# A change to a kernel

A Trainium2 kernel in Tile. Each change is traced through the code before it is run; then its result is given, and at the end why.

## The inputs

From the reference program:

~~~python
D_MODEL = 1024
BATCH = 1
SEQ = 1024
DEPTH = 1
ATT_HEADS = 16
ATT_KV_HEADS = 2
ATT_HEAD_DIM = 64
ATT_WIDTH = ATT_HEADS * ATT_HEAD_DIM
KV_WIDTH = ATT_KV_HEADS * ATT_HEAD_DIM
WINDOW = 128
ATT_BLOCK = 128
REL_BUCKETS = 32
REL_MAX_DIST = 128
SG_GROUPS = 8
SG_CHUNK = 128
SG_WIDTH = 1024
SG_GROUP_DIM = SG_WIDTH // SG_GROUPS
SSM_WIDTH = 2 * D_MODEL
SSM_HEAD_DIM = 64
SSM_HEADS = SSM_WIDTH // SSM_HEAD_DIM
SSM_GROUPS = 4
SSM_STATE = 128
SSM_CONV = 4
SSM_CHUNK = 128
SSM_CONV_DIM = SSM_WIDTH + 2 * SSM_GROUPS * SSM_STATE
N_BRANCHES = 3
IN_SIZES = (ATT_WIDTH, KV_WIDTH, KV_WIDTH, ATT_WIDTH,
            SG_WIDTH, SG_WIDTH, SG_WIDTH,
            SSM_WIDTH, SSM_CONV_DIM, SSM_HEADS,
            N_BRANCHES * D_MODEL)
IN_COLS = sum(IN_SIZES)
EPS = 1e-6
kernel_name = "hybrid_swa_sgu_ssd_gated_merge"
_first_inputs = setup_inputs
_narrow_inputs = setup_inputs
~~~

The reference program's inputs, by name, type and shape:

~~~text
x: float32 [1, 1024, 1024]
w_in: float32 [1, 1024, 13600]
norm_pre: float32 [1, 1024]
norm_post: float32 [1, 1024]
rel_bias: float32 [32, 16]
att_sinks: float32 [1, 16]
sg_ln_g: float32 [1, 1024]
sg_ln_b: float32 [1, 1024]
sg_w: float32 [1, 8, 128, 128]
sg_b: float32 [1, 8, 128]
ssm_conv_w: float32 [1, 4, 3072]
ssm_conv_b: float32 [1, 3072]
ssm_dt_bias: float32 [1, 32]
ssm_a_log: float32 [1, 32]
ssm_d: float32 [1, 32]
ssm_norm_g: float32 [1, 2048]
w_br_att: float32 [1, 1024, 1024]
w_br_sg: float32 [1, 1024, 1024]
w_br_ssm: float32 [1, 2048, 1024]
w_out: float32 [1, 1024, 1024]
~~~

## The kernel

This version passes the check below. Parts that the changes do not touch are left out, as marked.

~~~python
import math
from contextlib import ExitStack
import numpy as np
import concourse.bass as bass
import concourse.tile as tile
from concourse import mybir
from concourse.masks import make_identity
from concourse._compat import with_exitstack
F32 = mybir.dt.float32
F32R = mybir.dt.float32r
AF = mybir.ActivationFunctionType
ALU = mybir.AluOpType
AX = mybir.AxisListType
PSUM = bass.MemoryType.PSUM
DRAM = bass.MemoryType.DRAM
P = 128
S = 1024
D = 1024
NB = S // P
# ... lines 20 to 25 stand in the diff
               ("zs", 1024), ("zm", 2048), ("x", 2048), ("B", 512), ("C", 512), ("dt", 32),
               ("gate", 3072)):
    OFF[_n] = _o
    _o += _w
@with_exitstack
def hybrid_kernel(ctx, tc, t, out):
    nc = tc.nc
    V, A, G, T = nc.vector, nc.scalar, nc.gpsimd, nc.tensor
    ctx.enter_context(tc.manual_schedule(engines={mybir.EngineType.PE}))
    const = ctx.enter_context(tc.tile_pool(name="const", bufs=1))
    dram = ctx.enter_context(tc.tile_pool(name="dram", bufs=1, space=DRAM))
    wp = ctx.enter_context(tc.tile_pool(name="wp", bufs=1))
    ps_mm = ctx.enter_context(tc.tile_pool(name="ps_mm", bufs=3, space=PSUM))
    ps_tr = ctx.enter_context(tc.tile_pool(name="ps_tr", bufs=2, space=PSUM))
    ps_ac = ctx.enter_context(tc.tile_pool(name="ps_ac", bufs=3, space=PSUM))
    def psum(pool, tag):
        return pool.tile([P, 512], F32, name="ps_" + tag, tag=tag)
    ident = const.tile([P, P], F32, name="ident")
    make_identity(nc, ident)
# ... lines 45 to 54 stand in the diff
    def rsqrt(dst, src, scale):
        V.tensor_scalar(dst, src, scale, EPS, op0=ALU.mult, op1=ALU.add)
        G.tensor_tensor(dst, dst, mhalf, op=ALU.pow)
    def load_w(src, pool=wp, bufs=3, eng=V):
        n = src.shape[-1]
        raw = pool.tile([P, n], F32, name="raw", tag="raw", bufs=bufs)
        nc.sync.dma_start(out=raw, in_=src)
        hi = pool.tile([P, n], F32R, name="whi", tag="whi", bufs=bufs)
        lo = pool.tile([P, n], F32R, name="wlo", tag="wlo", bufs=bufs)
        A.copy(hi, raw)
        eng.tensor_tensor(lo, raw, hi.bitcast(F32), op=ALU.subtract)
        return hi, lo
    def ct_unit(src, rhs, evac, cuts=(KT,)):
        def run(ws):
            whi, wlo = ws[0]
            acc = {}
            for k1, half in [(k1, half) for k1 in cuts for half in range(2)]:
                k0 = ([0] + list(cuts))[list(cuts).index(k1)]
                if k0 == 0:
                    acc[half] = psum(ps_mm, "mm")
                ps = acc[half]
                for kt in range(k0, k1):
                    ks = slice(kt * P, (kt + 1) * P)
                    T.matmul(ps, lhsT=whi[:, ks], rhs=rhs(0, kt, half), start=kt == 0, stop=False)
                    T.matmul(ps, lhsT=whi[:, ks], rhs=rhs(1, kt, half), start=False, stop=False)
                    T.matmul(ps, lhsT=wlo[:, ks], rhs=rhs(0, kt, half), start=False, stop=kt == KT - 1)
                if k1 == KT:
                    evac(half, ps)
                yield 5.2 * (k1 - k0) / KT
        return [src], run
    def tc_unit(srcs, lhs, evac, n, mid=None, lead=False):
        def run(ws):
            per = KT // len(ws)
            acc = {}
            plan = [(tt, 0, KT) for tt in range(NB)]
            if lead:
                plan = [(tt, 0, KT - 1) for tt in range(3)] + [(tt, KT - 1, KT) for tt in range(3)] + plan[3:]
            for tt, k0, k1 in plan:
                if k0 == 0:
                    acc[tt] = psum(ps_mm, "mm")
                o = acc[tt][:, :n]
                for kt in range(k0, k1):
                    if mid is not None and kt == KT // 2:
                        mid(tt)
                    whi, wlo = ws[kt // per]
                    ks = slice((kt % per) * n, (kt % per) * n + n)
                    T.matmul(o, lhsT=lhs(0, kt, tt), rhs=whi[:, ks], start=kt == 0, stop=False)
                    T.matmul(o, lhsT=lhs(1, kt, tt), rhs=whi[:, ks], start=False, stop=False)
                    T.matmul(o, lhsT=lhs(0, kt, tt), rhs=wlo[:, ks], start=False, stop=kt == KT - 1)
                if k1 == KT:
                    evac(tt, o)
                yield 2.6 * (k1 - k0) / KT
        return srcs, run
    class Stream:
        def __init__(self):
            self.units, self.loaded, self.cur, self.debt = [], None, None, 0.0
        def add(self, *units):
            self.units.extend(units)
        def _load(self):
            srcs, run = self.units.pop(0)
            return run([load_w(s) for s in srcs])
        def _step(self):
            while True:
                if self.cur is None:
                    if self.loaded is None:
                        if not self.units:
                            return None
                        self.loaded = self._load()
                    self.cur, self.loaded = self.loaded, None
                if self.loaded is None and self.units:
                    self.loaded = self._load()
                c = next(self.cur, None)
                if c is not None:
                    return c
                self.cur = None
        def fill(self, us):
            self.debt += us
            while self.debt > 1.3:
                c = self._step()
                if c is None:
                    self.debt = 0.0
                    return
                self.debt -= c
        def drain(self):
            while self._step() is not None:
# ... lines 140 to 145 stand in the diff
    hp = ph1.enter_context(tc.tile_pool(name="hp", bufs=1, side="right"))
    hT = [hp.tile([P, KT, S], F32R, name=f"hT{i}") for i in range(2)]
    def h_ct(part, kt, half):
        return hT[part][:, kt, half * 512:(half + 1) * 512]
    def h_tc(part, kt, tt):
        return hT[part][:, kt, tt * P:(tt + 1) * P]
    def gate_unit(i, pool):
        def evac(half, ps):
            gt = pool.tile([P, 512], F32, name="gt", bufs=2)
            A.activation(gt, ps, AF.Tanh, scale=0.5)
            nc.sync.dma_start(out=gate_dr[i, :, half * 512:(half + 1) * 512], in_=gt)
        return ct_unit(t["w_gate"][i], h_ct, evac)
    def silu2(dst, ps):
        A.activation(dst, ps, AF.Tanh, scale=0.5)
# ... lines 160 to 166 stand in the diff
        V.memset(ones, 1.0)
        ssum = const.tile([P, 32], F32, name="ssum")
        gmask = sc.tile([P, P], F32, name="gmask")
        wcv = sc.tile([P, 24, 4], F32, name="wcv")
        bcv = sc.tile([P, 128], F32, name="bcv")[:, 0:24]
        sp = es.enter_context(tc.tile_pool(name="sp", bufs=1))
        xg, bc, z2 = {}, {}, {}
        def z_unit(g, j):
            def evac(half, ps):
                if j == 0:
                    z2[g, half] = sp.tile([P, 4, 512], F32, name="z2", bufs=2)
                silu2(z2[g, half][:, j, :], ps)
# ... lines 179 to 185 stand in the diff
            def load_x(tt):
                xt = xp.tile([P, D], F32, name="xt", bufs=2)
                for i in range(1 if tt else 2):
                    f = slice(i * 512, (i + 1) * 512) if tt == 0 else slice(0, D)
                    nc.sync.dma_start(out=xt[:, f], in_=t["x"][tt * P:(tt + 1) * P, f])
                return xt
            def norm(tt, xt):
# ... lines 193 to 197 left out
                rs = xp.tile([P, 1], F32, name="rs", bufs=2)
# ... lines 199 to 205 left out
            def flip(tt, hh):
                for i in range(2):
# ... lines 208 to 211 left out
                    src = ps.rearrange("p (k s) -> p k s", k=4)
                    dst = [h[:, i * 4:(i + 1) * 4, tt * P:(tt + 1) * P] for h in hT]
# ... lines 214 to 221 left out
            with tc.manual_schedule(engines={mybir.EngineType.DVE, mybir.EngineType.Activation}):
# ... lines 223 to 226 left out
                flip(0, hh.pop(0))
                first_w(2)
                hh[1] = norm(1, xts.pop(1))
                first_w(3)
            def first_pre(tt):
                if tt + 2 < NB:
                    hh[tt + 2] = norm(tt + 2, load_x(tt + 2))
# ... lines 234 to 248 stand in the diff
            V.tensor_scalar(dsk, dsk, 0.5, None, op0=ALU.mult)
            V.tensor_scalar(ng, ng, 0.5, None, op0=ALU.mult)
            nc.sync.dma_start(out=wcv, in_=t["conv_w"])
            nc.sync.dma_start(out=bcv, in_=t["conv_b"])
            tri = xp.tile([P, P], F32, name="tri")
            V.memset(tri, 1.0)
            G.affine_select(tri, tri, pattern=[[1, P]], compare_op=ALU.is_ge, fill=0.0, base=0,
                            channel_multiplier=-1)
# ... lines 257 to 259 left out
            flat = lambda x: x.rearrange("p c h -> p (c h)")
# ... lines 261 to 269 left out
            s2 = xp.tile([P, n], F32, name="s2")
# ... lines 271 to 276 left out
            V.scalar_tensor_tensor(e, e, 2.0, ab, op0=ALU.mult, op1=ALU.add)
            dt3 = e.rearrange("p (c h) -> p c h", c=NB)
            aneg = xp.tile([P, 32], F32, name="aneg")
            A.activation(aneg, alog, AF.Exp)
            adt = xp.tile([P, NB, 32], F32, name="adt")
            V.scalar_tensor_tensor(adt, dt3, -1.0, aneg.unsqueeze(1).broadcast_to([P, NB, 32]),
                                   op0=ALU.mult, op1=ALU.mult)
# ... lines 284 to 290 stand in the diff
            V.tensor_scalar(flat(edec), flat(edec), 0.5, None, op0=ALU.mult)
            ps = psum(ps_ac, "ac")
            T.matmul(ps[:, :n], lhsT=ones, rhs=flat(adt), start=True, stop=True)
            A.activation(flat(etot), ps[:, :n], AF.Exp)
            V.tensor_scalar(flat(dth), e, 0.5, None, op0=ALU.mult)
            for i in range(2):
                ps = psum(ps_tr, "tr")
                T.transpose(ps[:, :P], flat(acs)[:, i * P:(i + 1) * P], ident)
                at = xp.tile([P, P], F32, name="at", bufs=2)
                A.copy(at, ps[:, :P])
                nc.sync.dma_start(out=acs_dr[i * P:(i + 1) * P, :], in_=at)
        mp = es.enter_context(tc.tile_pool(name="mp", bufs=1, reuse_waits="tile"))
        def conv_unit(g, j):
            ti = (g * 4 + j, 16 + g, 20 + g)[max(j - 3, 0)]
# ... lines 305 to 311 stand in the diff
                    if j >= 4:
                        bc[g, j] = mp.tile([P, S], F32, name="bc", bufs=2)
                xr = bufs["xr"]
                f0 = half * 512
                acc = mp.tile([P, 512], F32, name="acc", bufs=3)
                A.copy(xr[:, 3 + f0:3 + f0 + 512], ps)
                A.activation(acc, ps, AF.Identity, scale=wcv[:, ti, 3:4], bias=bcv[:, ti:ti + 1])
                for k in range(3):
                    V.scalar_tensor_tensor(acc, xr[:, k + f0:k + f0 + 512], wcv[:, ti, k:k + 1], acc,
                                           op0=ALU.mult, op1=ALU.add)
                silu2((xg[g][:, j, :] if j < 4 else bc[g, j])[:, f0:f0 + 512], acc)
# ... lines 323 to 327 left out
        class Mix:
            def __init__(self, g):
                self.g, self.state, self.d = g, None, {}
            def decay(self, c):
                g = self.g
                seg = mp.tile([P, 8, P], F32, name="seg", bufs=3)
                rows = acs_dr[c * 32 + g * 8:c * 32 + g * 8 + 8, :]
                src = rows.rearrange("h l -> (h l)").unsqueeze(0).broadcast_to([P, 8 * P])
                nc.sync.dma_start(out=seg.rearrange("p h l -> p (h l)"), in_=src)
                self.d[c] = {"m": seg}
                if c > 0:
                    ea = mp.tile([P, 4, P], F32, name="ea", bufs=2)
                    for i in range(2):
                        src = rows.rearrange("(j i) l -> i j l", i=2)[i].unsqueeze(0).broadcast_to([64, 4, P])
                        nc.sync.dma_start(out=ea[i * 64:(i + 1) * 64], in_=src)
# ... lines 343 to 351 stand in the diff
                bT, cT = bc[g, 4][:, cs], bc[g, 5][:, cs]
                pg = psum(ps_tr, "tr")
                T.matmul(pg[:, 0:P], lhsT=bT, rhs=cT, start=True, stop=True)
                T.transpose(pg[:, P:2 * P], bT, ident)
                px = psum(ps_tr, "tr")
                for j in range(4):
                    T.transpose(px[:, j * P:(j + 1) * P], xg[g][:, j, cs], ident)
                gt = mp.tile([P, P], F32, name="gtm", bufs=2)
                V.tensor_tensor(gt, pg[:, 0:P], gmask, op=ALU.mult)
                d["b"] = mp.tile([P, P], F32, name="btok", bufs=2)
                A.copy(d["b"], pg[:, P:2 * P])
                d["x"] = mp.tile([P, 512], F32, name="xdt", bufs=2)
                V.tensor_tensor(v8(d["x"]), v8(px), hb(dth, c, g), op=ALU.mult)
                if c + 1 < NB:
                    d["xe"] = mp.tile([P, 512], F32, name="xde", bufs=2)
# ... lines 367 to 373 stand in the diff
                v4 = lambda x: x.rearrange("p (j l) -> p j l", j=4)
                if c > 0:
                    po = psum(ps_ac, "ac")
                    for j in range(4):
                        js = slice(j * P, (j + 1) * P)
                        T.matmul(po[:, js], lhsT=self.state[:, js], rhs=bc[g, 5][:, cs], start=True, stop=True)
                if c + 1 < NB:
                    pst = psum(ps_ac, "ac")
# ... lines 382 to 388 left out
                    new = mp.tile([P, 512], F32, name="st", bufs=2)
# ... lines 390 to 408 left out
            def sums(self, c):
                pn = psum(ps_tr, "tr")
                T.matmul(pn[:, 0:1], lhsT=self.d.pop(c)["ss"], rhs=ones[:, 0:1], start=True, stop=True)
                A.copy(ssum[:, self.g * 8 + c:self.g * 8 + c + 1], pn[:, 0:1])
        gates = iter(range(24))
        for g in range(4):
# ... lines 415 to 424 stand in the diff
            for i in range(NB + 3):
                if i < NB:
# ... lines 427 to 441 stand in the diff
        def k_evac(half, ps):
            fs = slice(half * 512, (half + 1) * 512)
            for kv in range(2):
                r = slice(kv * 64, (kv + 1) * 64)
                o = slice(64 - kv * 64, 128 - kv * 64)
                khi, klo = kk[kv]
# ... lines 448 to 451 left out
        qs, za = {}, {}
        def q_unit(pr):
            def evac(half, ps):
                if half == 0:
                    qs[pr] = [ac.tile([P, S], F32R, name=f"q{i}", bufs=2) for i in range(2)]
                fs = slice(half * 512, (half + 1) * 512)
                for i in range(2):
                    r = slice(i * 64, (i + 1) * 64)
                    o = slice(64 - i * 64, 128 - i * 64)
                    q = qs[pr][i]
                    A.activation(q[r, fs], ps[r], AF.Copy, scale=0.125)
                    V.scalar_tensor_tensor(q[o, fs], ps[r], 0.125, q[r, fs].bitcast(F32),
                                           op0=ALU.mult, op1=ALU.subtract)
            return ct_unit(t["w_q"][pr], h_ct, evac)
        def za_unit(pr):
            def evac(half, ps):
                if half == 0:
                    za[pr] = ac.tile([P, S], F32, name="za", bufs=3)
                silu2(za[pr][:, half * 512:(half + 1) * 512], ps)
            return ct_unit(t["w_za"][pr], h_ct, evac)
        st.add(ct_unit(t["w_k"], h_ct, k_evac), q_unit(0))
        st.drain()
        st.add(za_unit(0))
        ps = psum(ps_tr, "tr")
# ... lines 476 to 479 left out
        bias = ac.tile([P, 16, P], F32, name="bias")
        nc.sync.dma_start(out=bias, in_=t["rel"])
        sink = ac.tile([P, 128], F32, name="sink")[:, 0:16]
        bcast_load(sink, t["sinks"])
        own = ac.tile([P, 2, P], F32, name="own")
        V.memset(own, 1.0)
# ... lines 486 to 492 stand in the diff
            A.activation(vhl[kv][:, :, 0:64], vsl, AF.Copy, scale=0.5)
            V.scalar_tensor_tensor(vhl[kv][:, :, 64:P], vsl, 0.5, vhl[kv][:, :, 0:64].bitcast(F32),
                                   op0=ALU.mult, op1=ALU.subtract)
        steps, yst = {}, {}
        def att_scores(n):
            pr, b0 = n // 4, (n % 4) * 2
# ... lines 499 to 520 left out
            s4 = s.rearrange("p b i k -> p (b i) k")
# ... lines 522 to 530 left out
        def att_transpose(n):
# ... lines 532 to 540 left out
            for i in range(2):
# ... lines 542 to 546 left out
                G.affine_select(prv, f, pattern=[[0, 4], [-1, P]], compare_op=ALU.is_ge, fill=0.0, base=-1,
                                channel_multiplier=1)
                parts.append((cur, prv))
            steps[n] = parts
        def att_values(n):
# ... lines 552 to 555 left out
            for bb in range(2):
                b = b0 + bb
                o = po[:, bb * 256:(bb + 1) * 256]
                ops = [(b, parts[0][0]), (b, parts[1][0])]
# ... lines 560 to 564 left out
            lo = ac.tile([64, 512], F32, name="lo", bufs=1)
# ... lines 566 to 574 left out
            if n % 4 == 3:
                nc.sync.dma_start(out=y_dr[16 + pr], in_=yst[pr])
        for n in range(32 + 3):
            if n < 32:
                att_scores(n)
                if n % 4 == 0:
# ... lines 581 to 587 stand in the diff
            st.fill(2.6)
            if n >= 3:
# ... lines 590 to 680 stand in the diff
                rsb[0] = py.tile([P, S], F32, name="rsb", bufs=1)
                bcast_load(rsb[0], rs_dr[n // 4 * 8:n // 4 * 8 + 8, :].rearrange("c l -> (c l)"))
            G.tensor_tensor(raw, raw, rsb[0], op=ALU.mult)
        hi, lo = slot(n)
        A.copy(hi, raw)
# ... lines 686 to 691 stand in the diff
        gi = (2, 2, 0, 1)[un]
        gt = {}
        def rhs(part, kt, half):
            return ys[un * 8 + kt][part][:, half * 512:(half + 1) * 512]
        def evac(half, ps):
            if half == 0:
                gt[0] = pz.tile([P, S], F32, name="gld", bufs=2)
                nc.sync.dma_start(out=gt[0], in_=gate_dr[gi * 8 + dd])
            fs = slice(half * 512, (half + 1) * 512)
            m = merged[dd][:, fs]
            if un == 0:
                V.scalar_tensor_tensor(m, gt[0][:, fs], 1.0, ps, op0=ALU.add, op1=ALU.mult)
            else:
# ... lines 705 to 712 stand in the diff
        st.fill(5.2 * 8)
        if un < 3:
            for n in range(un * 8 + 8, un * 8 + 16):
                ys[n] = load_y(n)
        st.drain()
    ms = []
    for kt in range(KT):
        hi, lo = slot(32 + kt)
        A.activation(hi, merged[kt], AF.Copy, scale=0.5)
        V.scalar_tensor_tensor(lo, merged[kt], 0.5, hi.bitcast(F32), op0=ALU.mult, op1=ALU.subtract)
# ... lines 723 to 727 left out
    ssq = pz.tile([P, NB, 4], F32, name="ssq")
    def o_unit(qd):
        def evac(tt, o):
            cs = slice(qd * 256, (qd + 1) * 256)
            sq = pz.tile([P, 256], F32, name="sqo", bufs=1)
            A.activation(sq, o, AF.Square, accum_out=ssq[:, tt, qd:qd + 1])
# ... lines 734 to 740 stand in the diff
            rsqrt(rs, rs, 1.0 / D)
            for i in range(2 if tt == NB - 1 else 1):
                f = slice(i * 512, (i + 1) * 512) if tt == NB - 1 else slice(0, D)
                V.scalar_tensor_tensor(merged[tt][:, f], merged[tt][:, f], rs, xt[:, f],
                                       op0=ALU.mult, op1=ALU.add)
                nc.sync.dma_start(out=out[tt * P:(tt + 1) * P, f], in_=merged[tt][:, f])
        return tc_unit([t["w_out"][qd][i] for i in range(2)], m_tc, evac, 256, lead=qd == 0)
    st.add(*[o_unit(qd) for qd in range(4)])
    st.drain()
# ... lines 750 to 753 left out
def _layout(inp):
    a = {k: np.asarray(v) for k, v in inp.items()}
    w = a["w_in"][0]
    def cols(c0, n):
        return w[:, c0:c0 + n]
    def ct(m, tiles):
        return m.reshape(KT, P, tiles, P).transpose(2, 1, 0, 3).reshape(tiles, P, KT * P)
    def tcl(m, n):
        q = m.shape[1] // n
        return m.reshape(2, 4, P, q, n).transpose(3, 0, 2, 1, 4).reshape(q, 2, P, 4 * n)
    o = {}
    o["x"] = a["x"][0]
    first = np.concatenate([cols(OFF["vs"], 256), cols(OFF["v"], 128), cols(OFF["dt"], 32)], 1)
    o["w_first"] = first.reshape(4, 2, P, 416).transpose(0, 2, 1, 3).reshape(4, P, 832)
    o["w_zm"] = ct(cols(OFF["zm"], 2048), 16)
# ... lines 769 to 777 stand in the diff
                                ct(a["w_br_sg"][0], 8)], 0)
    o["g_pre"] = a["norm_pre"][0]
    o["g_post"] = a["norm_post"][0]
    o["rel"] = a["rel_bias"][_buckets()].transpose(0, 2, 1)
    o["sinks"] = a["att_sinks"][0]
    o["ln_g"] = a["sg_ln_g"][0].reshape(8, P).T
# ... lines 784 to 807 left out
~~~

## The check

Each version is built for the chip and then run in the instruction-level simulator with its race detector on. The run must end, and the outputs must be finite and agree with the reference within bounds. A version can fail by a data race, a semaphore race, a deadlock, NaN or inf, wrong values, a read of memory that it has not written, or a refusal by the build. The simulator fills memory that was never written with NaN and refuses most reads of bytes that still belong to an earlier tile. Tile gives a tile its slot at its first write; tiles of one tag take their slots in the order in which the code first writes them, while other ready work may be reordered; a deadlock over slots is found when the kernel is built.

## Change 1, to the kernel above

~~~diff
--- before.py
+++ after.py
@@ -20,6 +20,8 @@
 KT = D // P
 EPS = 1e-6
 NEG = -1e30
+NGATE = 12
+NPY = 3
 OFF = {}
 _o = 0
 for _n, _w in (("q", 1024), ("k", 128), ("v", 128), ("za", 1024), ("u", 1024), ("vs", 1024),
@@ -45,10 +47,12 @@
     mhalf_row = const.tile([P, 64], F32, name="mhalf_row")
     mhalf = mhalf_row[:, 0:1]
     V.memset(mhalf, -0.5)
+    bst = const.tile([P, NB, 4, 8], F32, name="bst")
     y_dr = dram.tile([32, P, S], F32, name="y_dr")
     gate_dr = dram.tile([24, P, S], F32, name="gate_dr")
     acs_dr = dram.tile([2 * P, P], F32, name="acs_dr")
-    v_dr = dram.tile([P, NB, 384], F32, name="v_dr")
+    v_dr = dram.tile([P, NB, P], F32, name="v_dr")
+    vs_dr = dram.tile([P, NB, D], F32, name="vs_dr")
     rs_dr = dram.tile([32, P], F32, name="rs_dr")
     def bcast_load(dst, src):
         nc.sync.dma_start(out=dst, in_=src.unsqueeze(0).broadcast_to([P, src.shape[-1]]))
@@ -140,6 +144,107 @@
                 pass
             self.debt = 0.0
     st = Stream()
+    class PairStream:
+        AHEAD = 4
+        def __init__(self, pool, lhs):
+            self.pool, self.lhs = pool, lhs
+            self.units, self.raw, self.ops, self.slot = [], {}, {}, None
+            self.prepared = self.done = self.loaded = 0
+            self.debt = 0.0
+        def add(self, *units):
+            self.units.extend(units)
+        def _load(self, u):
+            raw = []
+            for k in range(2):
+                r = wp.tile([P, 1024], F32, name="raw", tag="raw", bufs=3)
+                nc.sync.dma_start(out=r, in_=self.units[u][0][k])
+                raw.append(r)
+            (r1, r2) = raw
+            self.raw[u] = {"B11": r1[:, 0:512], "B12": r1[:, 512:], "B21": r2[:, 0:512], "B22": r2[:, 512:]}
+        def _sum(self, b, out, x, y, op):
+            b[out] = self.pool.tile([P, 512], F32, name="ts", bufs=3)
+            G.tensor_tensor(b[out], b[x], b[y], op=op)
+        def _prepare(self, q):
+            u, i = divmod(q, 7)
+            while self.loaded <= u:
+                self._load(self.loaded)
+                self.loaded += 1
+            b = self.raw[u]
+            if i == 1:
+                self._sum(b, "T3", "B22", "B12", ALU.subtract)
+                self._sum(b, "T2", "T3", "B11", ALU.add)
+                self._sum(b, "T1", "B12", "B11", ALU.subtract)
+                self._sum(b, "T4", "T2", "B21", ALU.subtract)
+            src = b[("B11", "T2", "B21", "T3", "T1", "T4", "B22")[i]]
+            if q % 2 == 0:
+                self.slot = [wp.tile([P, 1024], F32R, name=n, tag=n, bufs=3) for n in ("whi", "wlo")]
+            hi, lo = (x[:, q % 2 * 512:q % 2 * 512 + 512] for x in self.slot)
+            A.copy(hi, src)
+            V.tensor_tensor(lo, src, hi.bitcast(F32), op=ALU.subtract)
+            self.ops[q] = hi, lo
+            if i == 6:
+                del self.raw[u]
+        def _step(self):
+            n = 7 * len(self.units)
+            if self.done >= n:
+                return None
+            while self.prepared < min(n, self.done + 1 + self.AHEAD):
+                self._prepare(self.prepared)
+                self.prepared += 1
+            u, i = divmod(self.done, 7)
+            hi, lo = self.ops.pop(self.done)
+            self.done += 1
+            if i == 0:
+                self.ps, self.t = {}, {}
+            ps, t = self.ps, self.t
+            bank = "XYXZWYW"[i]
+            first = i not in (2, 6)
+            if first:
+                ps[bank] = psum(ps_mm, "mm")
+            o = ps[bank]
+            for kt in range(4):
+                ks = slice(kt * P, (kt + 1) * P)
+                h0, h1 = (self.lhs(i, part, kt) for part in range(2))
+                T.matmul(o, lhsT=hi[:, ks], rhs=h0, start=first and kt == 0, stop=False)
+                T.matmul(o, lhsT=hi[:, ks], rhs=h1, start=False, stop=False)
+                T.matmul(o, lhsT=lo[:, ks], rhs=h0, start=False, stop=kt == 3)
+            def tmp():
+                return self.pool.tile([P, 512], F32, name="tp", bufs=3)
+            dst, evac = self.units[u][1]
+            def block(b, x, op):
+                d = dst(b)
+                V.tensor_tensor(d, x, o, op=op)
+                evac(b, d)
+            if i == 0:
+                t["s1"] = tmp()
+                A.copy(t["s1"], o)
+            elif i == 1:
+                t["u2"] = tmp()
+                V.tensor_tensor(t["u2"], t["s1"], o, op=ALU.add)
+            elif i == 2:
+                evac(11, o)
+            elif i == 3:
+                t["u3"] = tmp()
+                V.tensor_tensor(t["u3"], t["u2"], o, op=ALU.add)
+            elif i == 4:
+                block(22, t["u3"], ALU.add)
+            elif i == 5:
+                block(21, t["u3"], ALU.subtract)
+            else:
+                block(12, t["u2"], ALU.add)
+            return 2.8
+        def fill(self, us):
+            self.debt += us
+            while self.debt > 1.4:
+                c = self._step()
+                if c is None:
+                    self.debt = 0.0
+                    return
+                self.debt -= c
+        def drain(self):
+            while self._step() is not None:
+                pass
+            self.debt = 0.0
     ph1 = ExitStack()
     edge = ph1.enter_context(tc.tile_pool(name="edge", bufs=1, side="right"))
     edge.tile([P, 120], F32, name="edge_pad")
@@ -160,7 +265,7 @@
         V.scalar_tensor_tensor(dst, dst, 1.0, ps, op0=ALU.add, op1=ALU.mult)
     with ExitStack() as es:
         sc = es.enter_context(tc.tile_pool(name="sc", bufs=1))
-        acs, etot, dth, edec = (sc.tile([P, NB, 32], F32, name=nm) for nm in ("acs", "etot", "dth", "edec"))
+        nacs, etot, dth, edec = (sc.tile([P, NB, 32], F32, name=nm) for nm in ("nacs", "etot", "dth", "edec"))
         dsk = sc.tile([P, 16], F32, name="dsk")
         ng = sc.tile([P, 16], F32, name="ng")
         ones = sc.tile([P, P], F32, name="ones")
@@ -179,7 +284,6 @@
             return ct_unit(t["w_zm"][g * 4 + j], h_ct, evac)
         with tc.tile_pool(name="xp", bufs=1) as xp:
             gpre = xp.tile([P, D], F32, name="gpre")
-            vt = xp.tile([P, NB, 384], F32, name="vt")
             dtr = xp.tile([P, NB, 32], F32, name="dtr")
             dtb = xp.tile([P, 32], F32, name="dtb")
             alog = xp.tile([P, 32], F32, name="alog")
@@ -234,15 +338,18 @@
                 if tt + 1 < NB:
                     flip(tt + 1, hh.pop(tt + 1))
             def first_evac(tt, o):
-                A.copy(vt[:, tt, :], o[:, 0:384])
+                vt = xp.tile([P, 384], F32, name="vt", bufs=3)
+                A.copy(vt, o[:, 0:384])
                 V.tensor_tensor(dtr[:, tt, :], o[:, 384:416], dtb, op=ALU.add)
+                V.bn_stats(bst[:, tt, 0, 0:6], vt[:, 0:256])
+                nc.sync.dma_start(out=vs_dr[:, tt, 0:256], in_=vt[:, 0:256])
+                nc.sync.dma_start(out=v_dr[:, tt, :], in_=vt[:, 256:384])
             bcast_load(dtb, t["dt_bias"])
             _, run = tc_unit(None, h_tc, first_evac, 416, mid=first_pre)
             st.add(*[z_unit(0, j) for j in range(4)])
             for _ in run(wfirst):
                 pass
             st.fill(5.2)
-            nc.sync.dma_start(out=v_dr, in_=vt)
             bcast_load(alog, t["a_log"])
             nc.sync.dma_start(out=dsk, in_=t["d_skip"])
             nc.sync.dma_start(out=ng, in_=t["norm_g"])
@@ -284,7 +391,9 @@
             st.fill(10.4)
             ps = psum(ps_ac, "ac")
             T.matmul(ps[:, :n], lhsT=tri, rhs=flat(adt), start=True, stop=True)
+            acs = xp.tile([P, NB, 32], F32, name="acs")
             V.tensor_copy(flat(acs), ps[:, :n])
+            V.tensor_scalar(flat(nacs), flat(acs), -1.0, None, op0=ALU.mult)
             ps = psum(ps_ac, "ac")
             T.matmul(ps[:, :n], lhsT=lowr, rhs=flat(adt), start=True, stop=True)
             A.activation(flat(edec), ps[:, :n], AF.Exp)
@@ -305,7 +414,7 @@
             bufs = {}
             def evac(half, ps):
                 if half == 0:
-                    bufs["xr"] = mp.tile([P, S + 128], F32, name="xr", bufs=2)
+                    bufs["xr"] = mp.tile([P, S + 32], F32, name="xr", bufs=2)
                     V.memset(bufs["xr"][:, 0:3], 0.0)
                     if j == 0:
                         xg[g] = mp.tile([P, 4, S], F32, name="xg", bufs=1)
@@ -343,9 +452,7 @@
                     A.activation(ea, ea, AF.Exp)
                     self.d[c]["ea"] = ea
                 for j in range(8):
-                    V.tensor_scalar(seg[:, j, :], seg[:, j, :], acs[:, c, g * 8 + j:g * 8 + j + 1], 0.0,
-                                    op0=ALU.subtract, op1=ALU.min)
-                A.activation(seg, seg, AF.Exp)
+                    A.activation(seg[:, j, :], seg[:, j, :], AF.Exp, bias=nacs[:, c, g * 8 + j:g * 8 + j + 1])
             def local(self, c):
                 g, d = self.g, self.d[c]
                 cs = slice(c * P, (c + 1) * P)
@@ -367,7 +474,8 @@
                     G.tensor_tensor(v8(d["xe"]), v8(d["x"]), hb(edec, c, g), op=ALU.mult)
                 d["y"] = mp.tile([P, 4, P], F32, name="y", bufs=3)
                 G.tensor_tensor(d["y"], xg[g][:, :, cs], col(dsk, g), op=ALU.mult)
-                V.tensor_tensor(d["m"], d["m"], gt.unsqueeze(1).broadcast_to([P, 8, P]), op=ALU.mult)
+                V.scalar_tensor_tensor(d["m"], d["m"], 1.0, gt.unsqueeze(1).broadcast_to([P, 8, P]),
+                                       op0=ALU.min, op1=ALU.mult)
             def scan(self, c):
                 g, d, y = self.g, self.d[c], self.d[c]["y"]
                 cs = slice(c * P, (c + 1) * P)
@@ -415,10 +523,8 @@
             st.add(*[conv_unit(g, j) for j in (4, 5, 0, 1, 2, 3)])
             st.drain()
             mix = Mix(g)
-            st.add(*[gate_unit(next(gates), mp) for _ in range(5)])
-            if g == 3:
-                st.add(*[gate_unit(next(gates), mp) for _ in range(1)])
-            else:
+            st.add(*[gate_unit(next(gates), mp) for _ in range(6 if g == 3 else 2)])
+            if g < 3:
                 st.add(*[z_unit(g + 1, j) for j in range(4)])
             mix.decay(0)
             st.fill(10.4)
@@ -427,15 +533,23 @@
                     mix.local(i)
                     if i + 1 < NB:
                         mix.decay(i + 1)
-                st.fill(2.6)
+                st.fill(2.2)
                 if 3 <= i:
                     mix.sums(i - 3)
                 if 1 <= i <= NB:
                     mix.scan(i - 1)
-                st.fill(2.6)
+                st.fill(2.2)
         V.tensor_scalar(ssum, ssum, 1.0 / 2048.0, EPS, op0=ALU.mult, op1=ALU.add)
         G.tensor_tensor(ssum, ssum, mhalf.broadcast_to([P, 32]), op=ALU.pow)
         st.drain()
+    vsp = ph1.enter_context(tc.tile_pool(name="vsp", bufs=1, side="right"))
+    def vs_unit(qd):
+        def evac(tt, o):
+            vt = vsp.tile([P, 256], F32, name="vst", bufs=3)
+            A.copy(vt, o)
+            V.bn_stats(bst[:, tt, qd, 0:6], o)
+            nc.sync.dma_start(out=vs_dr[:, tt, qd * 256:(qd + 1) * 256], in_=vt)
+        return tc_unit([t["w_vs"][qd - 1][i] for i in range(2)], h_tc, evac, 256)
     with ExitStack() as es:
         ac = es.enter_context(tc.tile_pool(name="ac", bufs=1, reuse_waits="tile"))
         kk = [[ac.tile([P, S], F32R, name=f"k{i}{j}") for j in range(2)] for i in range(2)]
@@ -486,7 +600,7 @@
         G.affine_select(own, own, pattern=[[0, 2], [-1, P]], compare_op=ALU.is_ge, fill=0.0, base=0,
                         channel_multiplier=1)
         va = ac.tile([P, NB, P], F32, name="va", tag="yst", bufs=2)
-        nc.sync.dma_start(out=va, in_=v_dr[:, :, 256:384])
+        nc.sync.dma_start(out=va, in_=v_dr)
         vhl = [ac.tile([P, NB, P], F32R, name=f"v{i}") for i in range(2)]
         for kv in range(2):
             vsl = va[:, :, kv * 64:(kv + 1) * 64]
@@ -581,7 +695,7 @@
                     if n // 4 + 1 < 8:
                         st.add(q_unit(n // 4 + 1), za_unit(n // 4 + 1))
                     else:
-                        st.add(*[gate_unit(i, ac) for i in gates])
+                        st.add(*[vs_unit(qd) for qd in range(1, 4)])
             st.fill(2.6)
             if 2 <= n < 34:
                 att_transpose(n - 2)
@@ -590,91 +704,132 @@
                 att_values(n - 3)
             if n == 3:
                 st.fill(2.6)
+    es7 = ExitStack()
+    sop = es7.enter_context(tc.tile_pool(name="sop", bufs=1, side="right", reuse_waits="tile"))
+    ep = es7.enter_context(tc.tile_pool(name="ep", bufs=1, side="right", reuse_waits="tile"))
+    sums = {i: [sop.tile([P, 4, 512], F32R, name=f"S{i}{part}") for part in range(2)] for i in (1, 2, 4)}
+    def blk(part, i, j):
+        return hT[part][:, j * 4:(j + 1) * 4, i * 512:(i + 1) * 512]
+    def h_pair(i, part, kt):
+        if i in (1, 4, 6):
+            return sums[{1: 2, 4: 1, 6: 4}[i]][part][:, kt, :]
+        return blk(part, *{0: (0, 0), 2: (0, 1), 3: (1, 0), 5: (1, 1)}[i])[:, kt, :]
+    def split(hi, lo, src):
+        A.copy(hi, src)
+        V.tensor_tensor(lo, src, hi.bitcast(F32), op=ALU.subtract)
+    pst = PairStream(ep, h_pair)
+    with tc.tile_pool(name="bp", bufs=1, reuse_waits="tile") as bp:
+        s3 = [bp.tile([P, 512], F32, name=f"s3{kt}") for kt in range(4)]
+        for kt in range(4):
+            r = {}
+            for i in range(2):
+                for j in range(2):
+                    r[i, j] = bp.tile([P, 512], F32, name=f"r{i}{j}", bufs=2)
+                    G.tensor_tensor(r[i, j], blk(0, i, j)[:, kt, :].bitcast(F32),
+                                    blk(1, i, j)[:, kt, :].bitcast(F32), op=ALU.add)
+            s1, s2, s4 = (bp.tile([P, 512], F32, name=f"s{i}") for i in (1, 2, 4))
+            G.tensor_tensor(s1, r[1, 0], r[1, 1], op=ALU.add)
+            G.tensor_tensor(s2, s1, r[0, 0], op=ALU.subtract)
+            G.tensor_tensor(s3[kt], r[0, 0], r[1, 0], op=ALU.subtract)
+            G.tensor_tensor(s4, r[0, 1], s2, op=ALU.subtract)
+            for i, x in ((1, s1), (2, s2), (4, s4)):
+                split(sums[i][0][:, kt, :], sums[i][1][:, kt, :], x)
+            st.fill(10.4)
         st.drain()
-    py = ctx.enter_context(tc.tile_pool(name="py", bufs=1, reuse_waits="tile"))
+        for kt in range(4):
+            split(blk(0, 1, 0)[:, kt, :], blk(1, 1, 0)[:, kt, :], s3[kt])
     with ExitStack() as es:
         gp = es.enter_context(tc.tile_pool(name="gp", bufs=1, reuse_waits="tile"))
         lng = gp.tile([P, 8], F32, name="lng")
         lnb = gp.tile([P, 8], F32, name="lnb")
-        sgb = gp.tile([P, 8, P], F32, name="sgb")
-        bst = gp.tile([P, NB, 4, 6], F32, name="bst")
-        vs = [gp.tile([P, D], F32, name=f"vs{c}") for c in range(NB)]
-        def layernorm(c):
-            mv = gp.tile([P, 2], F32, name="mv", bufs=2)
-            V.bn_aggr(mv, bst[:, c])
-            rs = gp.tile([P, 1], F32, name="rsv", bufs=2)
-            rsqrt(rs, mv[:, 1:2], 1.0)
-            V.tensor_scalar(vs[c], vs[c], mv[:, 0:1], rs, op0=ALU.subtract, op1=ALU.mult)
-        def vs_unit(qd):
-            def evac(tt, o):
-                A.copy(vs[tt][:, qd * 256:(qd + 1) * 256], o)
-                V.bn_stats(bst[:, tt, qd, :], o)
-                if qd == 3:
-                    layernorm(tt)
-            return tc_unit([t["w_vs"][qd - 1][i] for i in range(2)], h_tc, evac, 256)
-        zs = {}
-        def zs_unit(g):
-            def evac(half, ps):
-                if half == 0:
-                    zs[g] = gp.tile([P, S], F32, name="zs", bufs=2)
-                silu2(zs[g][:, half * 512:(half + 1) * 512], ps)
-            return ct_unit(t["w_zs"][g], h_ct, evac)
-        def u_unit(g):
-            def evac(half, ps):
-                zh = zs[g][:, half * 512:(half + 1) * 512]
-                V.scalar_tensor_tensor(zh, ps, 0.5, zh, op0=ALU.mult, op1=ALU.mult)
-            return ct_unit(t["w_u"][g], h_ct, evac)
+        mv = gp.tile([P, NB, 2], F32, name="mv")
+        rsv = gp.tile([P, NB], F32, name="rsv")
+        ones = gp.tile([P, P], F32, name="ones")
+        V.memset(ones, 1.0)
+        nc.sync.dma_start(out=lng, in_=t["ln_g"])
+        nc.sync.dma_start(out=lnb, in_=t["ln_b"])
+        for c in range(NB):
+            V.bn_aggr(mv[:, c, :], bst[:, c, :, 0:6])
+        V.tensor_scalar(rsv, mv[:, :, 1], EPS, None, op0=ALU.add)
+        G.tensor_tensor(rsv, rsv, mhalf.broadcast_to([P, NB]), op=ALU.pow)
+        zs, us, sg = {}, {}, {}
+        def zu_unit(g):
+            def dst(b):
+                if b == 21:
+                    zs[g, 1] = gp.tile([P, 512], F32, name="zs1", bufs=2)
+                    return zs[g, 1]
+                us[g, b // 10 - 1] = gp.tile([P, 512], F32, name="us", bufs=3)
+                return us[g, b // 10 - 1]
+            def evac(b, src):
+                if b == 11:
+                    zs[g, 0] = gp.tile([P, 512], F32, name="zs0", bufs=2)
+                    silu2(zs[g, 0], src)
+                elif b == 21:
+                    th = gp.tile([P, 512], F32, name="th", bufs=1)
+                    A.activation(th, src, AF.Tanh, scale=0.5)
+                    V.scalar_tensor_tensor(src, th, 1.0, src, op0=ALU.add, op1=ALU.mult)
+                if b in (12, 21):
+                    half = 0 if b == 12 else 1
+                    V.scalar_tensor_tensor(zs[g, half], us.pop((g, half)), 0.5, zs[g, half],
+                                           op0=ALU.mult, op1=ALU.mult)
+            return [t["w_zu"][g][k] for k in range(2)], (dst, evac)
+        def sg_load(g):
+            gs = slice(g * P, (g + 1) * P)
+            vg = gp.tile([P, NB, P], F32, name="vg", bufs=2)
+            nc.sync.dma_start(out=vg, in_=vs_dr[:, :, gs])
+            w = gp.tile([P, P], F32, name="sgw", bufs=2)
+            nc.sync.dma_start(out=w, in_=t["sg_wT"][:, g, :])
+            bb = gp.tile([P, P], F32, name="sgb", bufs=2)
+            bcast_load(bb, t["sg_b"][gs])
+            G.affine_select(w, w, pattern=[[1, P]], compare_op=ALU.is_ge, fill=0.0, base=0, channel_multiplier=-1)
+            G.tensor_tensor(vg, vg, mv[:, :, 0:1].broadcast_to([P, NB, P]), op=ALU.subtract)
+            V.tensor_tensor(vg, vg, rsv.unsqueeze(2).broadcast_to([P, NB, P]), op=ALU.mult)
+            sg[g] = vg, w, bb
         def sg_mix(g):
+            vg, w, bb = sg.pop(g)
+            pw = psum(ps_tr, "tr")
+            T.matmul(pw[:, 0:P], lhsT=ones, rhs=w, start=True, stop=True)
+            V.scalar_tensor_tensor(bb, pw[:, 0:P], lnb[:, g:g + 1], bb, op0=ALU.mult, op1=ALU.add)
             for half in range(2):
                 pm = psum(ps_ac, "ac")
                 for j in range(4):
-                    T.matmul(pm[:, j * P:(j + 1) * P], lhsT=vs[half * 4 + j][:, g * P:(g + 1) * P],
-                             rhs=sgw[:, g, :], start=True, stop=True)
+                    T.matmul(pm[:, j * P:(j + 1) * P], lhsT=vg[:, half * 4 + j, :], rhs=w, start=True, stop=True)
                 yt = gp.tile([P, 4, P], F32, name="yts", bufs=2)
                 V.scalar_tensor_tensor(yt, pm.rearrange("p (j s) -> p j s", j=4), lng[:, g:g + 1],
-                                       sgb[:, g:g + 1, :].broadcast_to([P, 4, P]), op0=ALU.mult, op1=ALU.add)
+                                       bb.unsqueeze(1).broadcast_to([P, 4, P]), op0=ALU.mult, op1=ALU.add)
                 ytf = yt.rearrange("p j s -> p (j s)")
-                V.tensor_tensor(ytf, ytf, zs[g][:, half * 512:(half + 1) * 512], op=ALU.mult)
+                V.tensor_tensor(ytf, ytf, zs.pop((g, half)), op=ALU.mult)
                 nc.sync.dma_start(out=y_dr[24 + g, :, half * 512:(half + 1) * 512], in_=ytf)
-        st.add(*[vs_unit(qd) for qd in range(1, 4)])
-        st.fill(5.2)
-        for c in range(NB):
-            nc.sync.dma_start(out=vs[c][:, 0:256], in_=v_dr[:, c, 0:256])
-            V.bn_stats(bst[:, c, 0, :], vs[c][:, 0:256])
-        nc.sync.dma_start(out=lng, in_=t["ln_g"])
-        nc.sync.dma_start(out=lnb, in_=t["ln_b"])
-        bcast_load(sgb.rearrange("p g s -> p (g s)"), t["sg_b"])
-        sgw = gp.tile([P, 8, P], F32, name="sgw")
-        nc.sync.dma_start(out=sgw, in_=t["sg_wT"])
-        for g in range(8):
-            G.affine_select(sgw[:, g, :], sgw[:, g, :], pattern=[[1, P]], compare_op=ALU.is_ge, fill=0.0,
-                            base=0, channel_multiplier=-1)
-        st.fill(5.2 * 12)
-        ones = gp.tile([P, P], F32, name="ones")
-        V.memset(ones, 1.0)
-        for g in range(8):
-            pw = psum(ps_ac, "ac")
-            T.matmul(pw[:, 0:P], lhsT=ones, rhs=sgw[:, g, :], start=True, stop=True)
-            V.scalar_tensor_tensor(sgb[:, g, :], pw[:, 0:P], lnb[:, g:g + 1], sgb[:, g, :],
-                                   op0=ALU.mult, op1=ALU.add)
+        def gate_pair(n):
+            def tile_(b):
+                return ep.tile([P, 512], F32, name="gt", bufs=3)
+            def evac(b, src):
+                gt = tile_(b) if b == 11 else src
+                A.activation(gt, src, AF.Tanh, scale=0.5)
+                i, half = NGATE + 2 * n + b % 10 - 1, b // 10 - 1
+                nc.sync.dma_start(out=gate_dr[i, :, half * 512:(half + 1) * 512], in_=gt)
+            return [t["w_gp"][n][k] for k in range(2)], (tile_, evac)
+        pst.add(*[zu_unit(g) for g in range(8)])
+        ngp = (24 - NGATE) // 2
+        pst.add(*[gate_pair(n) for n in range(ngp)])
         for g in range(9):
             if g < 8:
-                st.add(zs_unit(g), u_unit(g))
-                st.drain()
+                sg_load(g)
+                pst.fill(2.8 * 3)
             if g > 0:
                 sg_mix(g - 1)
-    ph1.close()
-    pz = ctx.enter_context(tc.tile_pool(name="pz", bufs=1, reuse_waits="tile"))
-    merged = [pz.tile([P, S], F32, name=f"mg{i}") for i in range(8)]
+            if g < 8:
+                pst.fill(2.8 * 4)
+    py = ctx.enter_context(tc.tile_pool(name="py", bufs=1, reuse_waits="tile"))
     spare = {}
     def slot(n):
         if n in spare:
             return spare.pop(n)
         k = n % 12
-        return [(py if k < 4 else pz).tile([P, S], F32R, name=f"y{i}", tag=f"y{i}_{k}") for i in range(2)]
+        return [(py if k < NPY else pz).tile([P, S], F32R, name=f"y{i}", tag=f"y{i}_{k}") for i in range(2)]
     rsb = {}
     def load_y(n, eng=V):
-        raw = py.tile([P, S], F32, name="yraw", bufs=4)
+        raw = py.tile([P, S], F32, name="yraw", bufs=2)
         nc.sync.dma_start(out=raw, in_=y_dr[n])
         if n < 16:
             if n % 4 == 0:
@@ -686,6 +841,13 @@
         eng.tensor_tensor(lo, raw, hi.bitcast(F32), op=ALU.subtract)
         return hi, lo
     ys = {}
+    for n in range(NPY):
+        ys[n] = load_y(n)
+    pst.drain()
+    es7.close()
+    ph1.close()
+    pz = ctx.enter_context(tc.tile_pool(name="pz", bufs=1, reuse_waits="tile"))
+    merged = [pz.tile([P, S], F32, name=f"mg{i}") for i in range(8)]
     for n in range(8, 12):
         spare[n] = slot(n)
     def br_unit(un, dd):
@@ -705,8 +867,8 @@
                 tm = pz.tile([P, 512], F32, name="tm", bufs=2)
                 V.scalar_tensor_tensor(tm, gt[0][:, fs], 1.0, ps, op0=ALU.add, op1=ALU.mult)
                 V.tensor_tensor(m, m, tm, op=ALU.add)
-        return ct_unit(t["w_br"][un * 8 + dd], rhs, evac, (4, 5, 6, 7, KT) if un == dd == 0 else (KT,))
-    for n in range(8):
+        return ct_unit(t["w_br"][un * 8 + dd], rhs, evac, (3, 4, 5, 6, 7, KT) if un == dd == 0 else (KT,))
+    for n in range(NPY, 8):
         ys[n] = load_y(n, G if n in (4, 5) else V)
     for un in range(4):
         st.add(*[br_unit(un, dd) for dd in range(8)])
@@ -734,7 +896,7 @@
             V.tensor_tensor(merged[tt][:, cs], o, gpost[:, cs], op=ALU.mult)
             if qd < 3:
                 return
-            xt = py.tile([P, D], F32, name="xt2", tag="yraw", bufs=4)
+            xt = pz.tile([P, D], F32, name="xt2", bufs=3)
             nc.sync.dma_start(out=xt, in_=t["x"][tt * P:(tt + 1) * P, :])
             rs = pz.tile([P, 1], F32, name="rso", bufs=2)
             V.tensor_reduce(rs, ssq[:, tt, :], axis=AX.X, op=ALU.add)
@@ -769,9 +931,14 @@
     o["w_vs"] = tcl(cols(OFF["vs"], 1024), 256)[1:]
     o["w_out"] = tcl(a["w_out"][0], 256)
     o["w_xbc"] = ct(cols(OFF["x"], 3072), 24)
-    o["w_gate"] = ct(cols(OFF["gate"], 3072), 24)
+    o["w_gate"] = ct(cols(OFF["gate"], P * NGATE), NGATE)
+    def pairs(m, n):
+        return m.reshape(2, 4, P, n, 2, P).transpose(3, 0, 2, 4, 1, 5).reshape(n, 2, P, 1024)
+    o["w_gp"] = pairs(cols(OFF["gate"] + P * NGATE, 3072 - P * NGATE), (24 - NGATE) // 2)
+    zu = np.stack([cols(OFF["zs"], 1024).reshape(D, 8, P), cols(OFF["u"], 1024).reshape(D, 8, P)], 2)
+    o["w_zu"] = pairs(zu.reshape(D, 2048), 8)
     o["w_k"] = ct(cols(OFF["k"], 128), 1)[0]
-    for nm in ("q", "za", "zs", "u"):
+    for nm in ("q", "za"):
         o["w_" + nm] = ct(cols(OFF[nm], 1024), 8)
     wb = a["w_br_ssm"][0]
     o["w_br"] = np.concatenate([ct(wb[:1024], 8), ct(wb[1024:], 8), ct(a["w_br_att"][0], 8),
~~~

### Trace

1. The hunks in order.
   - Constants `NGATE`, `NPY`.
   - `bst` moves to `const` and is padded to 8 floats. `v_dr` shrinks and `vs_dr` is new.
   - New class `PairStream`: tags `raw`, `whi`, `wlo`, `ts`, `tp`, and PSUM tag `mm`.
   - `acs` becomes `nacs` in `sc`, with a short-lived `acs` in `xp`.
   - `vt` becomes a rotating tile with stores per token tile.
   - `xr` shrinks to S + 32.
   - The decay exponent takes its subtraction as ACT bias, and the min moves after the exp.
   - Gate units fall to 12 and fills to 2.2. `vs_unit` moves to pool `vsp`.
   - `sums`, the `bp` pool, and S3 written into `hT`.
   - The spatial-gating block is rebuilt on pairs.
   - `py`/`pz` slots, `cuts`, `xt2`, and the layout arrays.

2. Is the seven-product algebra right? `pairs` gives tile k as [P, column block, kt, 128], so `r1[:, 0:512]` is B11 and `r2[:, 512:]` is B22. `blk(part, i, j)` is token half i, K half j.
   - T3 = B22−B12, T2 = T3+B11, T1 = B12−B11, T4 = T2−B21.
   - S1 = A21+A22, S2 = S1−A11, S3 = A11−A21, S4 = A12−S2.
   - Products in order: A11·B11, S2·T2, A12·B21, S3·T3, S1·T1, A22·T4, S4·B22.
   - C11 is product 0 plus product 2 in bank X. u2 is product 0 plus product 1, and u3 = u2 + product 3.
   - C22 = u3 + W, C21 = u3 − Y, and C12 = u2 + (W after product 6).

   This is the Winograd form with every sign in place.

3. Banks: "XYXZWYW". X is read by `A.copy(t["s1"], o)` after `stop`, then added to with `start` false. The Trainium skill's PSUM page says `last_mm` has no observable effect and that a synchronised mid-group read is allowed. No other `first_mm` falls in that bank, since a tile fills a whole bank. With three slots, X, Y and Z take one each; W and the second Y take the two that the first Y (after u2) and X (after C11 is read) give back. The next X takes Z's slot, and the next Y the slot of the second Y or of W, whichever is freed first. No bank waits on later PE work. Each VectorE instruction here has one PSUM input.

4. `ts` has 3 slots, yet `_prepare` at i == 1 makes T3, T2, T1 and T4. Does T4 deadlock? T4 reads T2, so it cannot take T2's slot. T3's last readers are the split at q = 7u+3, on ACT and VectorE. That split needs only a `whi` and a `wlo` slot.
   - For u = 0, q = 3 lies in the second of three `whi` tiles, which is free.
   - For u = 1, q = 10 lies in tile 5 and needs tile 2 back, so the products at q = 4 and 5 must be done. Both belong to the previous unit.

   Nothing on the way to T3's release uses T4. Even a GpSimd queue stalled at T4 closes no cycle.

5. `raw`: two tiles per unit over three slots. The next r1 takes the spare slot. The next r2 takes the old r1's slot, which is free once T3, T2, T1 and the B11 split are done; none of these needs the next unit. `tp`: s1, u2 and u3 are all dead by the end of the unit. These close.

6. Pair counts. `fill(2.8 * 3)` runs 3 steps and `fill(2.8 * 4)` runs 4, so unit g ends inside trip g. At trip 1, `sg_mix(0)` pops `zs[0, 0]` and `zs[0, 1]`, both set in trip 0. At trip 8, all 56 zs/u steps are done, so `gp` may close; only gate pairs remain, and they use `ep`. In `zu_unit`, 22 and 12 are the u halves 1 and 0, 21 is zs half 1, and 11 is zs half 0. Each `us.pop` follows its `dst`.

7. Does overwriting A21 in `hT` hurt a reader? `st.drain()` comes before the S3 split, so every vs matmul on the old block is written first and Tile orders the overwrite after it. Later `hT` reads go through `h_pair`, where index 3 wants S3 and index 5 wants the untouched A22. The `r` sums read `hT` before the overwrite.

8. Gates: 2+2+2+6 = 12 uses of the iterator, matching `w_gate` with 12 tiles. Pairs n = 0..5 write rows 12+2n and 13+2n, up to 23. The vs units started at n = 28 evacuate into `vsp`, which lives in `ph1`, so closing `ac` is harmless.

9. vs data. `first_evac` stores columns 0–255 of `vs_dr` and the three vs units store 256–1023. `bst[:, tt, 0..3, 0:6]` is fully written before `bn_aggr`, which reads only those six of eight. `va` reads `v_dr`, now exactly the v columns. `xr` needs 1027 columns and has 1056.

10. Space in bytes per partition, against about 212,800. `const` from the printed lines is 512+256+128+1024 = 1920 and `wp` is 36864, together 38784. The right side is 480+65536+3072+49152+18432 = 136672.
    - With `bp`: 38784+30720+136672 = 206176.
    - With `gp`: 38784+31392+136672 = 206848.
    - With `py` (24576+8192+4096 = 36864): 212320, which leaves about 500.
    - With `pz`: nine slot pairs 73728, merged 32768, gld 8192, tm 4096, xt2 12288 and small tiles of about 1216 make 132288, so 207936 with `py`. The gpost tile is left out; it adds at most 4096, which gives at most 212032.
    - In `ac`, `vsp` (3072) and `bst` (1024) equal the 4096 of the removed `gt`.
    - In the mixing phase `bst` adds 1024 and `xr` gives back 768, for a net +256. The total cannot be formed because some tiles are left out.

    The right-side pools close in stack order: `es7`, then `ph1`.

11. Decay: exp now takes acs[l] − acs[s] without a clamp. For l < s this is positive, because adt is negative. Over 128 tokens it passes 88 if the mean of dt·exp(a_log) exceeds about 0.7, and then exp gives inf. Next, `op0=ALU.min` with 1.0 turns inf into 1, and `gt`, masked to 0 there, gives 0. No inf·0 is formed, because the min comes first. For l ≥ s the exponent is at most rounding noise, so the min reproduces the old value. The values therefore hold. What remains is whether an intermediate inf appears and is refused; the input ranges are not printed, so this stays possible, not shown.

12. Other operands. The bias `nacs[:, c, k:k+1]` is a [P, 1] SBUF operand, written in the `xp` block. `acs` is transposed inside `xp`, before that pool closes. No GpSimd instruction added here has a PSUM operand: vg, the T sums and the S sums are all SBUF. DMAs touch only SBUF and DRAM.

13. Tail. `load_y(0..2)` uses `py` slots, with `rsb` loaded at n = 0 and still valid for n = 3. `cuts` (3,4,5,6,7,8) hold two of three `mm` banks and evacuate at KT. `spare` takes 8..11 from `pz` after it opens.

14. Weighing. No certain fault was found. The riskiest new access is T4's fourth tile in a three-slot tag, closed by the T3 split (`A.copy(hi, src)` at i == 3), which needs nothing from T4. What remains is the unclamped exp of step 11 and the thin space margin of step 10. The forecast is a pass.

Verdict before the run: it passes the check (chance of passing: 70 in 100).

### Result

The version produced NaN or inf.

~~~text
NonfiniteError: dt.float32@seg_1371_set+256:[[1024, 128], [1, 128]]_acted has 981 nonfinite elements, 5.987548828125%
~~~

## Trying a fix

Step 11 found this overflow. Offset 256 in the `seg` tile with extent [[1024, 128], [1, 128]] is `seg[:, 2, :]`, the `j` = 2 output of `A.activation`; 981 of its 16384 elements are nonfinite. The bound has to precede `AF.Exp`, and `nacs` alone can supply it.

~~~diff
--- before.py
+++ after.py
@@ -452,6 +452,10 @@
                     A.activation(ea, ea, AF.Exp)
                     self.d[c]["ea"] = ea
+                V.scalar_tensor_tensor(seg, seg, -1.0,
+                                       nacs[:, c, g * 8:g * 8 + 8].unsqueeze(2).broadcast_to([P, 8, P]),
+                                       op0=ALU.mult, op1=ALU.max)
                 for j in range(8):
-                    A.activation(seg[:, j, :], seg[:, j, :], AF.Exp, bias=nacs[:, c, g * 8 + j:g * 8 + j + 1])
+                    A.activation(seg[:, j, :], seg[:, j, :], AF.Exp, bias=nacs[:, c, g * 8 + j:g * 8 + j + 1],
+                                 scale=-1.0)
             def local(self, c):
                 g, d = self.g, self.d[c]
~~~

The new line leaves max(-acs[l], -acs[s]) in `seg`. With `scale=-1.0` and bias `nacs` the exponent is min(acs[l], acs[s]) - acs[s], never positive, and equal to the old clamped one. The later min with 1.0 stays harmless. No tile or byte is added, and one VectorE instruction per chunk replaces the former eight. The first run stopped in the mixing phase, so the pair products and the tail are still untested; that is the main risk. Chance of passing: 84 in 100.

The patched version stopped with an error in the simulator.

~~~text
RuntimeError: I-10212: start=False matmul into ps_mm_10176 outside an open accumulation group in that PSUM bank (none started, already stopped, or the data belongs to another group): missing start=True?
~~~

### A second try, on top of the first

The NaN is gone and a fault it hid now shows, one that step 3 let pass. The message names a `start=False` matmul into a `ps_mm` tile with no open group in its bank. In `PairStream._step` every product ends with `stop=kt == 3`. Bank X is thus stopped at i = 0, and at i = 2 `first` is false, so its first matmul has `start` false. W repeats this at i = 4 and i = 6. The tile number does not tell which came first, but i = 2 precedes i = 6. A repair can make each group whole. Leaving X and W open would make `A.copy` and `block(22, ...)` read an unfinished group; complete groups per product, with the two reused sums carried in `s1` and `u2`, avoid both reads.

~~~diff
--- before.py
+++ after.py
@@ -196,15 +196,11 @@
             self.done += 1
             if i == 0:
-                self.ps, self.t = {}, {}
-            ps, t = self.ps, self.t
-            bank = "XYXZWYW"[i]
-            first = i not in (2, 6)
-            if first:
-                ps[bank] = psum(ps_mm, "mm")
-            o = ps[bank]
+                self.t = {}
+            t = self.t
+            o = psum(ps_mm, "mm")
             for kt in range(4):
                 ks = slice(kt * P, (kt + 1) * P)
                 h0, h1 = (self.lhs(i, part, kt) for part in range(2))
-                T.matmul(o, lhsT=hi[:, ks], rhs=h0, start=first and kt == 0, stop=False)
+                T.matmul(o, lhsT=hi[:, ks], rhs=h0, start=kt == 0, stop=False)
                 T.matmul(o, lhsT=hi[:, ks], rhs=h1, start=False, stop=False)
                 T.matmul(o, lhsT=lo[:, ks], rhs=h0, start=False, stop=kt == 3)
@@ -223,5 +219,6 @@
                 V.tensor_tensor(t["u2"], t["s1"], o, op=ALU.add)
             elif i == 2:
-                evac(11, o)
+                V.tensor_tensor(t["s1"], t["s1"], o, op=ALU.add)
+                evac(11, t["s1"])
             elif i == 3:
                 t["u3"] = tmp()
@@ -229,4 +226,5 @@
             elif i == 4:
                 block(22, t["u3"], ALU.add)
+                V.tensor_tensor(t["u2"], t["u2"], o, op=ALU.add)
             elif i == 5:
                 block(21, t["u3"], ALU.subtract)
~~~

Each product now opens and stops its own group. C11 is `s1` plus product 2, and C12 is `u2` plus products 4 and 6, as before. `u3` has taken `u2` before `u2` grows. No SBUF tile is added; seven `mm` tiles per unit rotate over three slots, each released by reads that need no later product. Two VectorE additions per unit are new. The code after this block has not run, so a fault in the tail is the remaining risk. Chance of passing: 80 in 100.

The patched version passed the check.

The run confirms both patches together on this check; the patched version was not run on a chip. The first patch alone did not pass it, and the second was not run without the first. Where the second try says that the NaN is gone, the message had said only nonfinite; by the code's arithmetic the values removed were inf. The last patch cures the refused accumulation: each product opens and stops its own group. It gives up accumulating in banks X and W, at the price of two VectorE additions per unit. Another place is `stop`, held back at i = 0 and i = 4, but that leaves the reads inside an open group, which no run tested.

## Why change 1 failed

For the exp, the deciding rule comes from the check text and the first message: inf on the way fails. The removed `op0=ALU.subtract, op1=ALU.min` against 0.0 kept positive exponents out of `AF.Exp` before the change. On a chip (not run), the later min and the mask would by the code's arithmetic discard these values, so likely only the checker objects.

The second rule comes from the simulator's message: a matmul issued as these are, with `start` false, needs in the simulator a group that is still open in its bank, and a `stop` ends it. By the Trainium skill's PSUM page the written-bits outlast a stop on trn2, so there the addition would likely still happen. Before the change `ct_unit` and `tc_unit` stopped a group only at `kt == KT - 1`, and evacuated it after that.

The trace in hindsight. Step 11 reached the right line and then went wrong. "The values therefore hold" is true, by the code's arithmetic, of the result after the min and the mask; the fault was to leave the refusal as "possible, not shown". Step 14 turned that into a pass, and named T4's fourth tile, not the unclamped exp, as the riskiest new access. That tile closed no cycle: the patched version, which keeps it, passed.

The trace gave too little weight to an inf that is removed before the output. The printed check says that a version fails by "NaN or inf" and does not limit this to the outputs.

The input draws are not printed, so the size was not certain. The bar was low, though: 127 differences with a mean `adt` magnitude near 0.7.

Step 3 saw that bank X is added to after its `stop` and answered with what the hardware does. It did not ask whether the simulator lets a stopped group go on, and the same question stood open for bank W.

Step 10's other worry, the thin space margin, did not bite: this version was built and reached the simulator.

To carry over. When a change moves a clamp from before an exp to after it, bound the exponent over the masked entries too. If the check refuses inf on the way, a later min or mask does not excuse the overflow. When a bank is added to again, look for a `stop` in between: what the hardware ignores, the simulator may refuse.
